# A change to a kernel

A Trainium2 kernel in raw Bass. Each change is traced through the code before it is run; then its result is given, and at the end why.

## The inputs

From the reference program:

~~~python
D_MODEL = 1024
BATCH = 1
SEQ = 1024
DEPTH = 2
N_META = 16
HEAD_DIM = 64
N_HEADS = D_MODEL // HEAD_DIM
N_A_LAYERS = DEPTH // 2
N_B_LAYERS = DEPTH - N_A_LAYERS
DECAY_LORA = 64
ICLR_LORA = 64
VRES_LORA = 32
Q_BLOCK = 128
NORM_EPS = 1e-6
GN_EPS = 64e-5
A_IN_WIDTH = 4 * D_MODEL + DECAY_LORA + ICLR_LORA
kernel_name = "yoco_rwkv7_fox_hybrid"
_drawn_inputs = setup_inputs
def setup_inputs(seed: int = 0) -> dict:
    key = jax.random.key(seed)
    ks = iter(jax.random.split(key, 40))
    D, H, NA, NB = D_MODEL, N_HEADS, N_A_LAYERS, N_B_LAYERS
    def nrm(shape, scale):
        return scale * jax.random.normal(next(ks), shape, jnp.float32)
    def unif(shape):
        return jax.random.uniform(next(ks), shape, jnp.float32, 0.05, 0.95)
    return {
        "x": nrm((BATCH, SEQ, D), 1.0),
        "meta_tokens": nrm((N_META, D), 1.0),
        "a_norm": 1.0 + nrm((NA, D), 0.1),
        "a_w_in": nrm((NA, D, A_IN_WIDTH), D ** -0.5),
        "a_shift_mu": unif((NA, A_IN_WIDTH)),
        "a_vres_down": nrm((NA - 1, D, VRES_LORA), D ** -0.5),
        "a_vres_mu": unif((NA - 1, VRES_LORA)),
        "a_vres_up": nrm((NA - 1, VRES_LORA, D), VRES_LORA ** -0.5),
        "a_vres_bias": 0.5 + nrm((NA - 1, D), 0.1),
        "a_decay_up": nrm((NA, DECAY_LORA, D), 0.5 * DECAY_LORA ** -0.5),
        "a_decay_bias": -0.5 + nrm((NA, D), 0.5),
        "a_iclr_up": nrm((NA, ICLR_LORA, D), ICLR_LORA ** -0.5),
        "a_iclr_bias": nrm((NA, D), 0.1),
        "a_k_k": 0.85 + nrm((NA, D), 0.05),
        "a_k_a": 1.0 + nrm((NA, D), 0.05),
        "a_r_k": nrm((NA, D), 0.1),
        "a_gn_w": 1.0 + nrm((NA, D), 0.1),
        "a_gn_b": nrm((NA, D), 0.02),
        "a_w_out": nrm((NA, D, D), 0.5 * D ** -0.5),
        "kv_norm": 1.0 + nrm((D,), 0.1),
        "kv_w": nrm((D, 2 * D + H), D ** -0.5),
        "kv_f_bias": 3.0 + nrm((H,), 0.5),
        "k_norm": 1.0 + nrm((HEAD_DIM,), 0.1),
        "b_norm": 1.0 + nrm((NB, D), 0.1),
        "b_w_in": nrm((NB, D, 2 * D), D ** -0.5),
        "b_q_norm": 1.0 + nrm((NB, HEAD_DIM), 0.1),
        "b_w_out": nrm((NB, D, D), 0.5 * D ** -0.5),
    }
def setup_inputs(seed=0):
    import zlib
    import numpy as np
    out = dict(_drawn_inputs(seed))
    spreads = {}
    factors = {'meta_tokens': 3.75,
     'a_decay_up': 3.6,
     'a_iclr_bias': 5.31,
     'a_k_k': 8.0,
     'a_k_a': 4.152,
     'a_gn_b': 8.0,
     'kv_norm': 4.775,
     'kv_f_bias': 2.835,
     'k_norm': 8.0,
     'b_norm': 4.862,
     'b_q_norm': 7.581}
    for name, (base, spread) in spreads.items():
        noise = np.random.default_rng([zlib.crc32(name.encode()), seed]).standard_normal(out[name].shape)
        drawn = base * np.exp(spread * noise) if base else spread * noise
        out[name] = __import__('jax').numpy.asarray(drawn.astype(out[name].dtype))
    for name, factor in factors.items():
        out[name] = (out[name] * factor).astype(out[name].dtype)
    return out
~~~

## The kernel

This version passes the check below. Parts that the changes do not touch are left out, as marked.

~~~python
from contextlib import ExitStack
import numpy as np
import concourse.bass as bass
from concourse import mybir
F32 = mybir.dt.float32
F32R = mybir.dt.float32r
BF16 = mybir.dt.bfloat16
ALU = mybir.AluOpType
ACT = mybir.ActivationFunctionType
AX = mybir.AxisListType
P = 128
D = 1024
SEQ = 1024
META = 16
T = SEQ + META
HD = 64
H = D // HD
KO = D // P
SEG = 348
TP = 3 * SEG
CH = 64
NT = 9
OFF = NT * P - T
TW = OFF + TP
LORA = 64
A_COLS = 4 * D + 2 * LORA
RMS_EPS = 1e-6
GN_EPS = 64e-5
KK_FLOOR = 1e-12
C_DECAY = float(np.exp(-0.5)) / 2
LN_SCALE = 2.0 ** 20
MASKED = -1e30
SCALE = HD ** -0.5
(Q_MUR, Q_MUK, Q_MUV, Q_MUZ, Q_DB, Q_IB, Q_KK, Q_KA, Q_RK, Q_GW, Q_GB,
 Q_NR, Q_NK, Q_NV, Q_NZ, Q_HDB, Q_HIB, Q_NKA) = range(18)
NQ = 18
ROW_LORA, ROW_AN, ROW_KVN, ROW_BN, ROW_KN, ROW_QN, NROWS = 88, 89, 97, 105, 113, 114, 115
C_LORA = NQ * KO
C_AN, C_KVN, C_BN, C_KN, C_QN, C_NLORA = (C_LORA + 1, C_LORA + 9, C_LORA + 17, C_LORA + 25,
                                          C_LORA + 26, C_LORA + 27)
NCOLS = C_LORA + 28
# ... lines 42 to 56 left out
        self.proj_done = sem("proj_done")
# ... lines 58 to 152 left out
        self.f_logit = sem("f_logit")
# ... lines 154 to 165 left out
        self.b_done = sem("b_done")
        self.b_evac = sem("b_evac")
# ... lines 168 to 177 left out
        self.smax = sem("smax")
        self.mcol_ready = sem("mcol_ready")
        self.m_row_done = sem("m_row_done")
        self.m_row = sem("m_row")
# ... lines 182 to 199 left out
def build(nc, x, meta, rows, w_in, up, w_out, kv_w, f_bias, b_w_in, b_w_out, ident_d, masks_d, levels_d,
          causal_d, out):
    ctx = ExitStack()
    with ctx:
        def sb(name, shape, dt=F32):
            return ctx.enter_context(nc.sbuf_tensor(name, shape, dt))
        S = Signals(lambda name: ctx.enter_context(nc.semaphore(name)))
        X_LOADED = (S.x_loaded0, S.x_loaded1, S.x_loaded2, S.x_loaded3)
        W_LOADED = (S.w_loaded0, S.w_loaded1)
        O_LOADED, FIN_STORED = (S.o_loaded0, S.o_loaded1), (S.fin_stored0, S.fin_stored1)
        XT_LOADED = (S.xt_loaded0, S.xt_loaded1)
        P_DONE, P_MASKED = (S.p_done0, S.p_done1), (S.p_masked0, S.p_masked1)
        X_DONE, X_COPIED = (S.x_done0, S.x_done1), (S.x_copied0, S.x_copied1)
        H_LOADED, C_ROWS = (S.h_loaded0, S.h_loaded1), (S.c_rows0, S.c_rows1)
        xt_scr = nc.dram_tensor("xt_scr", (P, KO * TP), F32, kind="Internal").ap()
        oa_scr = nc.dram_tensor("oa_scr", (KO, P, TP), F32, kind="Internal").ap()
        ob_scr = nc.dram_tensor("ob_scr", (KO, P, SEQ), F32, kind="Internal").ap()
        c_scr = nc.dram_tensor("c_scr", (H, 2, TP), F32, kind="Internal").ap()
# ... lines 218 to 231 left out
        EPS_RMS, EPS_GN, LN_BACK = (cst[:, i:i + 1] for i in range(3))
# ... lines 233 to 238 left out
        ARENA = 24288
        with nc.sbuf_tensor("arena", [P, ARENA], F32) as arena:
# ... lines 241 to 246 left out
        EXTRA = slice(HD, HD + 3)
        ARENA_B = 13848
        arena_b = sb("arena_b", [P, ARENA_B])
        chi, clo = (a[:, 2:4, :, :].rearrange("p s k c -> p (s k c)")[:, 0:TP] for a in (wh, wl))
        ps = ctx.enter_context(nc.psum_tensor("ps", [P, 8, 512], F32))
        at = [0]
        def carve(n):
            at[0] += n
            assert at[0] <= ARENA, at[0]
            return arena[:, at[0] - n:at[0]]
        def carve_b(n):
            at[0] += n
            assert at[0] <= ARENA_B, at[0]
            return arena_b[:, at[0] - n:at[0]]
# ... lines 261 to 269 left out
        SEG_T = [(0, META + 2 * P)] + [(META + i * P, META + (i + 2) * P) for i in (2, 4, 6)]
        NSEG, SW = len(SEG_T), META + 2 * P
# ... lines 272 to 295 left out
        at[0] = 0
        kb, qb, zb, vb, bsq, brs, zg = (carve_b(TP) for _ in range(7))
        vflat = [carve_b(NT * P).rearrange("p (t x) -> p t x", t=NT) for _ in range(2)]
        pt = [carve_b(512) for _ in range(4)]
        ob, den = carve_b(SEQ), carve_b(SEQ)
        mcol = carve_b(KO)
        mpart = carve_b(3 * KO)
# ... lines 303 to 311 left out
        G = [ps[:, 0:3, 0:SEG], ps[:, 3:6, 0:SEG]]
        GO = [ps[:, 1:4, 0:SEG], ps[:, 4:7, 0:SEG]]
        def seg3(a):
            return a.rearrange("p (c t) -> p c t", c=3)
        def param(c, n=1):
            return params[:, c:c + n]
        def q(i):
            return pp[:, i:i + 1]
        def f32(a):
            return a.bitcast(F32)
        TILE_TOK = [META] + [P] * KO
        TILE_AT = [0] + [META + P * i for i in range(KO)]
        STATS = ((0, 4), (4, NT))
        PARTS_X = [(0, 4), (4, 7), (7, NT)]
        PART_T = [(TILE_AT[a], TILE_AT[b - 1] + TILE_TOK[b - 1]) for a, b in PARTS_X]
        N_XN = len(PARTS_X) * KO
        N_XL = N_XN // 2
        tmp_x = [sq2[i // 2][:, (i % 2) * TP // 2:(i % 2 + 1) * TP // 2] for i in range(4)]
        N_A = 1
        N_AO = N_A + 4 * KO
        N_F = N_AO + KO
        N_B = N_F + 1
        N_BO = N_B + 4 * KO
        A_ORDER = [Q_MUK, Q_MUV, Q_MUR, Q_MUZ]
        UNITS = [(qb_, kt) for qb_ in range(2) for kt in range(4 * qb_ + 5)]
        NU = len(UNITS)
        def unit(w):
            qb_, kt = UNITS[w]
            q0 = max(qb_ * 512, kt * P - META)
            n_q = qb_ * 512 + 512 - q0
            off = META + q0 - kt * P
            return min(P, T - kt * P), q0, n_q, off, max(0, min(P - off, n_q))
        KSEG = [(t, i, 512 * i, min(512 * i + 512, META + (t + 1) * P)) for t in range(KO)
                for i in range(-(-(META + (t + 1) * P) // 512))]
        NS = len(KSEG)
        L_VROW1, L_K, L_SK, L_Q, L_SQ, L_V, L_VROW0, L_Z = 0, 2, 5, 8, 11, 14, 17, 19
        NCH = 22
        B_G, B_SM, B_ST, B_PV = (0, 1), (2, 3), (4, 5), (6, 7)
        def chunk(p, local):
            return NCH * p + NCH - 2 + local
        GROUPS = [(0, 1), (2, 3), (4,), (5, 6), (7, 8), (9, 10), (11, 12), (13,)]
        def proj(j, i, *between):
            return [("proj", j, i, 0), *between, ("proj", j, i, 1)]
        def order(e, more):
            maxima = iter([("smax", 1 - e, i) for i in range(NS)])
            def m(n):
                return [next(maxima) for _ in range(n)]
            fill = [[] for _ in GROUPS]
            if e == 0:
                fill[0] = [("vrow", 1, 0), ("vrow", 1, 1), ("stackk", 1), ("stackq", 1)]
                if more:
                    fill[1] = proj(0, 0)
                    fill[2] = m(2) + proj(0, 1, *m(2))
                    fill[3] = m(2) + proj(0, 2, *m(2))
                    fill[4] = ([("sumsq", 0, i) for i in range(3)] + [("den", 1), ("rsq", 0)] + m(1) + proj(1, 0, *m(2)))
                    fill[5] = [("norm", 0)] + m(2) + proj(1, 1, *m(1))
                    fill[6] = [("maxrow", 1)] + proj(1, 2) + [("gated", 1)]
                    fill[7] = [("gate",)]
                else:
                    fill[1] = [("wsplit",)]
                    fill[2] = m(3)
                    fill[3] = m(3) + [("orow", 0)]
                    fill[4] = m(3) + [("den", 1), ("orow", 1)]
                    fill[5] = m(3) + [("gated", 1), ("orow", 2)]
                    fill[6] = m(2) + [("gate",), ("orow", 3)]
                    fill[7] = [("maxrow", 1)]
            elif more:
                fill[0] = [("sumsq", 1, i) for i in range(3)] + [("den", 0), ("rsq", 1)] + proj(2, 0) + [("stackk", 0)]
                fill[1] = proj(2, 1) + [("norm", 1), ("stackq", 0)]
                fill[2] = proj(2, 2) + [("gated", 0)]
                fill[3] = [("vrow", 0, 0), ("vrow", 0, 1)] + m(2) + proj(3, 0, *m(2))
                fill[4] = m(2) + proj(3, 1, *m(2))
                fill[5] = m(2) + [("proj", 3, 2, 0)] + m(2)
                fill[6] = m(2) + [("wsplit",)]
                fill[7] = [("maxrow", 0), ("proj", 3, 2, 1)]
            else:
                for i in range(3):
                    fill[1 + i] = [("orow", 4 + i)]
                fill[2] = [("den", 0), ("gated", 0)] + fill[2]
            steps = [("scores", e, 0)]
            for g in range(len(GROUPS)):
                steps += fill[g]
                if g + 1 < len(GROUPS):
                    steps += [("scores", e, g + 1)]
                steps += [("weighted", e, g)]
            return steps
        def first_round():
            def of(j):
                return sum([proj(j, i) for i in range(3)], [])
            return (of(0) + [("sumsq", 0, i) for i in range(3)] + [("rsq", 0), ("norm", 0), ("forget",)]
                    + of(1) + [("sumsq", 1, i) for i in range(3)] + [("rsq", 1), ("norm", 1)]
                    + [("stackk", 0)] + proj(2, 0) + proj(2, 1) + [("stackq", 0)] + proj(2, 2)
                    + [("vrow", 0, i) for i in range(2)]
                    + [("smax", 0, i) for i in range(5)] + of(3)
                    + [("smax", 0, i) for i in range(5, NS)] + [("maxrow", 0)])
        LEVELS = 6
        B_SY, B_R, B_P, B_M, B_GA = 0, (1, 2), 3, (4, 5), (6, 7)
        XT_, X_ = 0, 1
# ... lines 410 to 412 left out
        S_COLS, Y_AT, META_AT = slice(0, CH), 4 * CH, 6 * CH
        HALVES = (slice(0, CH), slice(CH, P))
        A_BA, A_BR, A_KA, A_KR = (slice(i * CH, (i + 1) * CH) for i in range(4))
        R_A, R_B, R_K, R_V, R_Q = range(5)
        AFTER_A = 3 * 4 * KO
        def head(e):
            return slice(e * HD, (e + 1) * HD)
        def tiles(s_):
            return [(0, 2 * s_ + 1), (1, 2 * s_ + 2)] + ([(2, 0)] if s_ == 0 else [])
        def blocks(s_):
            return [(2 * j + e, j, e) for j, _ in tiles(s_) for e in range(2)]
        def far(x, c):
            return HALVES[c if x == 0 else 1 - c]
        def p_cols(x, n=1):
            return slice(AT_0 + x * CH, AT_0 + (x + n) * CH)
        def xt_cols(nb, x, n=1):
            return slice(AT_0 + (x - nb) * CH, AT_0 + (x - nb + n) * CH)
        def local_cols(u):
            c0 = (u if u < 3 else 2 - u % 2) * P
            return slice(c0, c0 + P)
        def tiles_before(p, s_):
            return NT * p + (2 * s_ + 1 if s_ else 0)
        def unit_back(p, s_, n):
            return (p, s_ - n) if s_ >= n else (p - 1, s_ - n + NSEG)
        def level(p, s_, l):
            return 3 * (NSEG * p + s_) + l % 3
        PARTS = ((0, 3), (3, 6), (6, KO))
        FRONT_IN = [[("decay",), ("k", 0)],
# ... lines 441 to 447 left out
        FRONT_ONLY = ([("low",)] + FRONT_IN[0] + FRONT_IN[1] + [("first", 2, 0), ("first", 2, 1)] + FRONT_IN[2]
                      + [("first", 3, 0), ("first", 3, 1)] + sum(FRONT_IN[3:6], []) + [("rsqrt",)]
                      + sum(FRONT_IN[6:], []))
        EARLY = [[], [("p", 0)], [("x", 0), ("q",)], [("p", 1)], [("x", 1)], [("p", 2)], [("x", 2)], []]
        LATE = [[("p", 3)], [("x", 3)], [("p", 4)], [("x", 4)], [("p", 5)], [("x", 5)], [("wu",)], [("mm",)]]
        BOTH = [[], [("px", 0, 3)], [("px", 4, 0)], [("px", 1, 4)], [("px", 5, 1)], [("px", 2, 5)], [("wx",)], []]
        CHAIN = [[("chain", 1)], [("chain", 2)], [("chain", 3)], [("y",)], [], [], [], []]
# ... lines 455 to 490 left out
        def last_round_order():
            steps, row = [], 0
            for st_ in round_order(NSEG - 1, True, True, True, False, False):
                steps.append(st_)
                if st_[0] in ("x", "wu"):
                    steps.append(("orow", row))
                    row += 1
            return steps
        def tail_order():
            pieces = [("ao", m, k) for k in range(KO - 1) for m in range(2)]
            steps = []
            for st_ in round_order(1, False, False, True, False, False):
                steps.append(st_)
                if st_[0] in ("chain", "y", "gn1"):
                    steps.append(pieces.pop(0))
            return steps + pieces
        block = ctx.enter_context(nc.Block())
        @block.sync
        def _(sp_):
# ... lines 510 to 519 left out
            def load_w(n, src, slot, wait):
                if wait is not None:
                    sync.wait_ge(S.w_lo, wait)
                    if not isinstance(wait, int):
                        sync.sem_inc(S.w_asked, 1)
                sync.dma_start(wr[:, slot, :, 0:src.shape[2]], src).then_inc(W_LOADED[slot], 16)
# ... lines 526 to 567 left out
            def load_h(m):
                if m >= 2:
                    sync.wait_ge(S.fin_sum, m - 1)
                sync.dma_start(hres[m % 2], xt_scr[:, m * TP + META:m * TP + T]).then_inc(H_LOADED[m % 2], 16)
# ... lines 572 to 602 left out
            def scale_w(slot, gain, loaded, width=P):
                pool.wait_ge(W_LOADED[slot], loaded)
                pool.tensor_tensor(wr[:, slot, :, 0:width], wr[:, slot, :, 0:width],
                                   param(gain, KO).unsqueeze(2).to_broadcast([P, KO, width]),
                                   ALU.mult).then_inc(S.w_scaled, 1)
# ... lines 608 to 679 left out
            def scale_b(q_, j):
                scale_w((N_B + j) % 2, (C_KVN, C_BN)[j % 2], 32 * q_ + 16 * ((N_B + j) // 2 + 1))
# ... lines 682 to 700 left out
            def store_ob(p, e):
                pool.wait_ge(S.o_gated, 2 * p + e + 2)
                pool.dma_start(ob_scr[p][head(e), :], ob[head(e), :]).then_inc(S.ob_stored, 16)
                pool.wait_ge(S.ob_stored, 16 * (2 * p + e) + 16)
                pool.sem_inc(S.ob_free, 1)
# ... lines 706 to 723 left out
        def _(act):
            def split_hi(slot, loaded, scaled, hi_free, width=P, slot_hi=None):
                if scaled is None:
                    act.wait_ge(W_LOADED[slot], loaded)
                else:
                    act.wait_ge(S.w_scaled, scaled)
                if hi_free is not None:
                    act.wait_ge(S.proj_done, hi_free + AFTER_A)
                act.activation(wh[:, slot if slot_hi is None else slot_hi, :, 0:width], wr[:, slot, :, 0:width], ACT.Copy).then_inc(S.w_hi, 1)
            def normalise():
                act.wait_ge(S.h_sumsq, len(PARTS_X) + 1)
                act.activation(seg3(rstd), G[0], ACT.Ln, scale=1.0 / D, bias=EPS_RMS).then_inc(S.h_ln, 1)
                act.wait_ge(S.h_ln, 3)
                act.activation(rstd, rstd, ACT.Exp, scale=-0.5).then_inc(S.h_rstd, 1)
                for k in range(KO):
                    act.wait_ge(S.xn_mul, N_XN + k + 1)
                    act.activation(xh[:, k, :], sq2[k % 2], ACT.Copy).then_inc(S.x_hi, 1)
            def split_a(q_, j, half, after):
                act.wait_ge(W_LOADED[(N_A + j) % 2], 32 * q_ + 16 * ((N_A + j) // 2 + 1))
                if after is not None:
                    act.wait_ge(S.proj_done, after)
                k = slice(4 * half, 4 * half + 4)
                act.activation(wh[:, j, k, :], wr[:, (N_A + j) % 2, k, :], ACT.Copy)\
                    .then_inc(S.w_hi if half else S.w_half, 1)
            def load_x(t):
                act.dma_start(xrow[t], x[(t - 1) * P:t * P, :]).then_inc(X_LOADED[t % 4], 16)
# ... lines 750 to 787 left out
            act.wait_ge(S.proj_done, 1)
            act.activation(mut_lo[:, 2 * SEG + 1:], G[0][:, 2, :], ACT.Copy, scale=param(C_LORA)).then_inc(S.mu_done, 1)
            act.wait_ge(S.shifted, 1)
            for t0, t1 in ((0, SEG_T[0][1]), (SEG_T[0][1], TP)):
                act.activation(lo[0:LORA, t0:t1], lo[0:LORA, t0:t1], ACT.Tanh).then_inc(S.lora_tanh, 1)
            def split_row(r, k):
                act.wait_ge(O_LOADED[k % 2], 16 * (KO // 2 * (r // 2) + k // 2 + 1))
                src = osq[k % 2] if r == 1 else obq[k % 2]
                act.activation(xh[:, k, 0:src.shape[1]], src, ACT.Copy).then_inc(S.x_hi, 1)
            def round_act_a(p, s_, steps):
# ... lines 798 to 806 left out
                def mu(j, name):
                    act.wait_ge(S.proj_done, 4 * F + j + 2)
                    if not begin:
                        act.wait_ge(S.shifted, 4 * F - 4 + j + 2)
                        act.wait_ge(S.mu_done, 4 * F - 4 + j + 2)
                    m = n + 2 if s1 else n
                    act.activation(mut[j][:, 1:m], ps[:, B_GA[(0, 1, 0, 0)[j]], 0:m - 1], ACT.Copy, scale=q(name))\
                        .then_inc(S.mu_done, 1)
                def copy_up(pair):
                    src = upall[:, pair * P:(pair + 1) * P] if isinstance(pair, int) else upall[:, bass.ds(pair * P, P)]
                    act.activation(upf, src, ACT.Copy).then_inc(S.up_copied, 1)
                for st_ in steps:
# ... lines 819 to 873 left out
                    elif kind == "rsqrt":
# ... lines 875 to 878 left out
                        if norm:
                            act.wait_ge(S.kk_guard, F + 1)
                            act.activation(bon_s, bon_s, ACT.Ln, scale=LN_SCALE).then_inc(S.kk_ln, 1)
                        if group:
                            act.wait_ge(S.gn_var, n2 + 1)
# ... lines 884 to 970 left out
            def split_b(p, j):
                act.wait_ge(S.w_scaled, 4 * p + 6 + j)
                act.wait_ge(S.b_done, NCH * p + (15, 20, 25, 31)[j])
                act.activation(wh[:, (N_B + j) % 2, :, :], wr[:, (N_B + j) % 2, :, :], ACT.Copy).then_inc(S.w_hi, 1)
            def round_act(p, steps, c_next):
                first = p < 0
                for st_ in steps:
                    kind = st_[0]
# ... lines 979 to 986 left out
                    elif kind == "orow":
                        if st_[1] == 0:
                            act.wait_ge(S.b_done, NCH * KO - 2)
                        split_row(3, st_[1])
                    elif kind == "proj":
                        j, i, half = st_[1:]
                        n_ = chunk(p, (L_K, L_Q, L_V, L_Z)[j] + i)
                        if i == 0 and j < 3 and half == 0:
                            if first and j == 0:
                                split_hi((N_B + 1) % 2, None, 3, N_B)
                            else:
                                split_b(p, j + 1)
                        if half == 0:
                            continue
                        act.wait_ge(S.b_done, n_ + 1)
                        if i == 0 and not first:
                            if j < 2:
                                act.wait_ge(S.stacked, 10 * p + (6, 10)[j])
                            elif j == 3:
                                act.wait_ge(S.bz_gate, p + 1)
                        bank = i if first and j == 0 else B_G[(i + (L_K, L_Q, L_V, L_Z)[j]) % 2]
                        act.activation((kb, qb, vb, zb)[j][:, i * SEG:(i + 1) * SEG], ps[:, bank, 0:SEG],
                                       ACT.Copy).then_inc(S.b_evac, 1)
                        if i == 2 and j < 2:
                            act.wait_ge(S.b_evac, n_ + 1)
                            if j:
                                act.wait_ge(S.b_done, chunk(p, L_SK) + 3)
                            act.activation(bsq, (kb, qb)[j], ACT.Square).then_inc(S.hn_sq, 1)
                    elif kind == "sumsq":
                        j, i = st_[1:]
                        local = (L_SK, L_SQ)[j] + i
                        n_ = chunk(p, local)
                        act.wait_ge(S.b_done, n_ + 1)
                        if i == 0 and not (first and j == 0):
                            act.wait_ge(S.hn_full, 2 * p + 2 + j)
                        act.activation(brs[:, i * SEG:(i + 1) * SEG], ps[:, B_G[local % 2], 0:SEG], ACT.Ln,
                                       scale=1.0 / HD, bias=EPS_RMS).then_inc(S.b_evac, 1)
                    elif kind == "den":
                        n_ = 2 * (p - st_[1]) + st_[1]
                        if n_ >= 0:
                            act.wait_ge(S.pv_read, 2 * n_ + 2)
                            act.activation(den[head(st_[1]), :], den[head(st_[1]), :], ACT.Ln).then_inc(S.d_ln, 1)
                            if ("rsq", 1 - st_[1]) not in steps:
                                act.wait_ge(S.d_ln, n_ + 1)
                                act.activation(den[head(st_[1]), :], den[head(st_[1]), :], ACT.Exp, scale=-1.0)\
                                    .then_inc(S.d_recip, 1)
                    elif kind == "forget":
                        act.wait_ge(S.f_logit, 1)
                        act.activation(f_a[0:H, :], f_in[0:H, :], ACT.Abs).then_inc(S.f_abs, 1)
                        act.wait_ge(S.f_abs, 1)
                        act.activation(f_a[0:H, :], f_a[0:H, :], ACT.Exp, scale=-1.0).then_inc(S.f_abs, 1)
                        act.wait_ge(S.f_abs, 2)
                        act.activation(f_a[0:H, :], f_a[0:H, :], ACT.Ln, bias=1.0).then_inc(S.f_ln, 1)
                        act.wait_ge(S.c_scaled, 1)
                        act.activation(chi[0:H, :], f_b[0:H, :], ACT.Copy).then_inc(S.c_hi, 1)
                    elif kind == "rsq":
                        j = st_[1]
                        act.wait_ge(S.b_evac, chunk(p, (L_SK, L_SQ)[j]) + 3)
                        act.activation(brs, brs, ACT.Exp, scale=-0.5).then_inc(S.hn_rstd, 1)
                        n_ = 2 * p - 1 + j
                        if ("den", 1 - j) in steps and n_ >= 0:
                            act.wait_ge(S.d_ln, n_ + 1)
                            act.activation(den[head(1 - j), :], den[head(1 - j), :], ACT.Exp, scale=-1.0)\
                                .then_inc(S.d_recip, 1)
                    elif kind == "stackk":
                        e = st_[1]
                        q_ = p + 1 - e
                        d = slice(e * HD, (e + 1) * HD)
                        if first:
                            act.wait_ge(S.setup_bp, 8)
                            act.wait_ge(S.c_stored, 32)
# ... lines 1058 to 1060 left out
                    elif kind == "stackq":
# ... lines 1062 to 1065 left out
                        act.activation(qa[e][d, :], qb[d, :], ACT.Copy).then_inc(S.st_hi, 1)
                    elif kind == "vrow":
                        e, i = st_[1:]
                        local = (L_VROW0, L_VROW1)[e] + i
                        act.wait_ge(S.b_done, chunk(p, local) + 1)
                        if p + e > 0:
                            act.wait_ge(S.pv_done, NU * (2 * p + 1 - e))
                        c = slice(e * HD, (e + 1) * HD)
                        bank = ps[:, B_G[local % 2], :]
                        if i == 0:
                            act.activation(vflat[e][:, 0:7, c], bank[:, 0:7 * HD].rearrange("p (t c) -> p t c", c=HD),
                                           ACT.Copy).then_inc(S.b_evac, 1)
                        else:
                            act.activation(vflat[e][:, 7, c], bank[:, 0:HD], ACT.Copy)
                            act.activation(vflat[e][0:META, 8, c], bank[0:META, HD:2 * HD], ACT.Copy)\
                                .then_inc(S.b_evac, 1)
                    elif kind == "gate":
                        act.wait_ge(S.o_gated, 2 * p + 1)
                        act.wait_ge(S.b_evac, chunk(p - 1, L_Z) + 3)
                        act.activation(zg, zb, ACT.Tanh, scale=0.5).then_inc(S.bz_tanh, 1)
                    elif kind == "maxrow":
                        e = st_[1]
                        q_ = p + 1 - e
                        for a in range(2):
                            act.wait_ge(S.m_row_done, 4 * q_ + 2 * e + a + 1)
                            act.activation(qb2[e][HD:HD + 1, META + a * 512:META + (a + 1) * 512], ps[0:1, B_SM[a], :],
                                           ACT.Copy, scale=-1.0).then_inc(S.m_row, 1)
                    elif kind == "scores":
                        e, g = st_[1:]
                        for i, w in enumerate(GROUPS[g]):
                            n_k, q0, n_q, _, _ = unit(w)
                            n_ = NU * (2 * p + e) + w
                            act.wait_ge(S.st_done, n_ + 1)
                            if n_ >= 4:
                                act.wait_ge(S.pv_done, n_ - 3)
                            act.activation(pt[n_ % 4][0:n_k, 0:n_q], ps[0:n_k, B_ST[i], 0:n_q], ACT.Exp,
                                           scale=SCALE).then_inc(S.p_exp, 1)
                    elif kind == "weighted":
# ... lines 1104 to 1106 left out
                        if kt == 4 * qb_ + 4:
# ... lines 1108 to 1112 left out
                            act.wait_ge(S.pv_done, NU * (2 * p + e) + w + 1)
                            act.activation(den[b, c], ps[o, B_PV[qb_], :], ACT.Copy).then_inc(S.pv_read, 1)
            round_act(-1, first_round(), [c_scr[0], None])
            split_b(0, 0)
# ... lines 1117 to 1133 left out
        def _(dve):
            def split_lo(slot, n, width=P, raw=None):
                dve.wait_ge(S.w_hi, n + 1)
                dve.tensor_tensor(wl[:, slot, :, 0:width], wr[:, slot if raw is None else raw, :, 0:width],
                                  f32(wh[:, slot, :, 0:width]), ALU.subtract).then_inc(S.w_lo, 1)
            def normalise():
                dve.wait_ge(S.h_rstd, 3)
                def lo(k):
                    dve.wait_ge(S.x_hi, N_XN + KO + k + 1)
                    dve.tensor_tensor(xl[:, k, :], sq2[k % 2], f32(xh[:, k, :]), ALU.subtract).then_inc(S.x_lo, 1)
                for k in range(KO):
                    if k >= 2:
                        lo(k - 2)
                        dve.wait_ge(S.x_lo, N_XL + KO + k - 1)
                    dve.tensor_tensor(sq2[k % 2], h_t[:, k, :], rstd, ALU.mult).then_inc(S.xn_mul, 1)
                lo(KO - 2)
                lo(KO - 1)
            def row_diag(t):
                n = TILE_TOK[t]
                dve.tensor_scalar(diag[t][0:n, 0:n], ident[0:n, 0:n], row_stat[0:n, t:t + 1], None, ALU.mult)\
                    .then_inc(S.x_diag, 1)
            def x_normed(i):
                c, k = i // KO, i % KO
                t0, t1 = PART_T[c]
                dve.wait_ge(S.h_sumsq, c + 1)
                if i >= 4 and i % 2:
                    dve.wait_ge(S.setup_pool, 6 + (i - 4) // 2 + 1)
                elif i >= 4:
                    dve.wait_ge(S.x_lo, (i - 4) // 2 + 1)
                dve.scalar_tensor_tensor(tmp_x[i % 4][:, 0:t1 - t0], h_t[:, k, t0:t1], param(C_AN + k),
                                         ps[:, 4 + c, 0:t1 - t0], ALU.mult, ALU.mult).then_inc(S.xn_mul, 1)
            def x_low(i):
                (t0, t1), k = PART_T[i // KO], i % KO
                dve.wait_ge(S.x_hi, i + 1)
                dve.tensor_tensor(xl[:, k, t0:t1], tmp_x[i % 4][:, 0:t1 - t0], f32(xh[:, k, t0:t1]), ALU.subtract)\
                    .then_inc(S.x_lo, 1)
# ... lines 1170 to 1240 left out
            def split_lo_a(q_, j, half):
                k = slice(4 * half, 4 * half + 4)
                if half:
                    dve.wait_ge(S.w_hi, 4 * q_ + N_A + j + 1)
                else:
                    dve.wait_ge(S.w_half, 4 * q_ + j + 1)
                lo_ = dve.tensor_tensor(wl[:, j, k, :], wr[:, (N_A + j) % 2, k, :], f32(wh[:, j, k, :]), ALU.subtract)
                if half:
                    lo_.then_inc(S.w_lo, 1)
# ... lines 1250 to 1259 left out
            def split_row(r, k):
                dve.wait_ge(S.x_hi, N_XN + KO * (r - 1) + k + 1)
                src = osq[k % 2] if r == 1 else obq[k % 2]
                dve.tensor_tensor(xl[:, k, 0:src.shape[1]], src, f32(xh[:, k, 0:src.shape[1]]), ALU.subtract)\
                    .then_inc(S.x_lo, 1)
# ... lines 1265 to 1275 left out
                def shift(out_, j, keep):
                    dve.wait_ge(S.mu_done, 4 * F + j + 2)
                    c = slice(2, n + 2) if s1 else slice(0, n)
                    dve.scalar_tensor_tensor(out_, ps[:, B_GA[(0, 1, 0, 0)[j]], c], q(keep), mut[j][:, c],
                                             ALU.mult, ALU.add).then_inc(S.shifted, 1)
                def start_pair():
                    dve.tensor_copy(gp[:, :], pp[:, Q_GW:Q_GW + 2]).then_inc(S.gn_params, 1)
# ... lines 1283 to 1355 left out
                        def mask(lo_, hi_):
                            m = masks[:, lo_:hi_].unsqueeze(1).unsqueeze(1).to_broadcast([P, 2, nj, hi_ - lo_])
                            return dve.tensor_tensor(am[:, :, j0:j0 + nj, lo_:hi_], got[:, :, :, lo_:hi_], m, ALU.mult)
# ... lines 1359 to 1474 left out
            g = G[N_F % 2]
            dve.tensor_scalar(seg3(f_in[0:H, :]), g[0:H], fb_in[0:H, :], None, ALU.add).then_inc(S.f_logit, 1)
            dve.memset(vflat[0][:, :, HD:], 1.0).then_inc(S.setup_b, 1)
            dve.memset(vflat[1][:, :, 0:HD], 1.0).then_inc(S.setup_b, 1)
# ... lines 1479 to 1482 left out
            def round_dve(p, steps):
                for st_ in steps:
# ... lines 1485 to 1496 left out
                    elif kind == "forget":
                        dve.wait_ge(S.f_logit, 1)
                        dve.wait_ge(S.f_abs, 1)
                        dve.tensor_scalar(f_in[0:H, :], f_in[0:H, :], 0.0, None, ALU.min).then_inc(S.f_min, 1)
# ... lines 1501 to 1535 left out
                    elif kind == "smax":
# ... lines 1537 to 1540 left out
                        dve.tensor_reduce(mpart[:, 3 * t + part:3 * t + part + 1], ps[:, B_SM[i % 2], 0:k1 - k0],
                                          AX.X, ALU.max).then_inc(S.smax, 1)
                        if i == NS - 1:
                            dve.wait_ge(S.smax, base + NS)
                            dve.tensor_reduce(mcol, mpart.rearrange("p (t i) -> p t i", i=3), AX.X, ALU.max)\
                                .then_inc(S.mcol_ready, 1)
# ... lines 1547 to 1557 left out
                    elif kind == "gated":
                        b, q_ = head(st_[1]), p - st_[1]
                        n_ = 2 * q_ + st_[1]
                        if n_ >= 0:
                            dve.wait_ge(S.d_recip, n_ + 1)
                            dve.wait_ge(S.pv_free, 2 * n_ + 2)
                            dve.scalar_tensor_tensor(ob[b, :], ob[b, :], 0.5, den[b, :], ALU.mult, ALU.mult)\
                                .then_inc(S.o_scaled, 1)
                            dve.wait_ge(S.o_scaled, n_ + 1)
                            dve.wait_ge(S.bz_gate, q_ + 1)
                            dve.tensor_tensor(ob[b, :], ob[b, :], zg[b, META:T], ALU.mult).then_inc(S.o_gated, 1)
# ... lines 1569 to 1586 left out
        def _(pe):
            def products(group, slot, width=P, segs=3, seg=SEG, channels=range(KO)):
                for c in range(segs):
                    acc = group[0:width, c, 0:seg]
                    t = slice(c * seg, (c + 1) * seg)
                    for k in channels:
                        pe.matmul(acc, wh[:, slot, k, 0:width], xh[:, k, t], start=(k == 0), stop=False)
                        pe.matmul(acc, wl[:, slot, k, 0:width], xh[:, k, t], start=False, stop=False)
                        mm = pe.matmul(acc, wh[:, slot, k, 0:width], xl[:, k, t], start=False, stop=(k == KO - 1))
                return mm
            def over(group, lhs, src):
                for c in range(3):
                    mm = pe.matmul(group[:, c, :], lhs, src[:, c * SEG:(c + 1) * SEG], start=True, stop=True)
                return mm
            pe.wait_ge(S.consts_loaded, 96)
            pe.transpose(ps[:, 7, 0:NROWS], prow[0:NROWS, :], ident[0:NROWS, 0:NROWS]).then_inc(S.param_tr, 1)
            def spread(c):
                a, b = PARTS_X[c]
                pe.wait_ge(S.x_diag, 4 if c == 0 else NT)
                for t in range(a, b):
                    n, t0 = TILE_TOK[t], TILE_AT[t] - TILE_AT[a]
                    mm = pe.matmul(ps[:, 4 + c, t0:t0 + n], all_ones[0:n, :], diag[t][0:n, 0:n], start=True, stop=True,
                                   skip_group_check=True)
                mm.then_inc(S.h_sumsq, 1)
# ... lines 1611 to 1638 left out
            def round_pe_a(p, s_, steps):
# ... lines 1640 to 1651 left out
                p_even, p_odd = (ps[:, b, 0:n + 2 if s1 else n] for b in B_GA)
                def product(j, bank, part):
                    if part == 0:
                        pe.wait_ge(S.w_lo, 4 * q_ + N_A + j + 2)
                    t = slice(t0 - 2 if s1 else t0, t1)
                    for k in range(*PARTS[part]):
                        pe.matmul(bank, wh[:, j, k, :], xh[:, k, t], start=(k == 0), stop=False)
                        pe.matmul(bank, wl[:, j, k, :], xh[:, k, t], start=False, stop=False)
                        mm = pe.matmul(bank, wh[:, j, k, :], xl[:, k, t], start=False, stop=(k == KO - 1))
                    if part == 2:
                        mm.then_inc(S.proj_done, 1)
# ... lines 1663 to 1679 left out
                def x_ready(l):
                    h = l // 3
                    pu, su = (early, late)[h]
                    pe.wait_ge(P_MASKED[h], level(pu, su, l) + 1)
                    if l == 1:
                        pe.wait_ge(X_COPIED[0], level(pu, su, 0) + 1)
                    if l == 3 and has_early:
                        pe.wait_ge(S.ar_masked, 5 * p + s_ + 2)
                    elif l > 3 and has_early:
                        pe.wait_ge(X_COPIED[0], level(*early, l - 4) + 1)
                    elif h == 0 and has_late:
                        pe.wait_ge(X_COPIED[1], level(*late, l) + 1)
                def wu_ready():
                    pe.wait_ge(X_COPIED[1], level(*late, LEVELS - 1) + 1)
                    pe.wait_ge(S.q_copied, n1 + 1)
                    if has_early:
                        pe.wait_ge(P_MASKED[0], level(*early, 2) + 1)
                def p_seed(nb):
                    pe.matmul(ps[:, B_P, 0:nb * CH], identb[:, :],
                              identc[:, :].unsqueeze(1).to_broadcast([P, nb, CH]), start=True, stop=False,
                              skip_group_check=True)
                def p_block(l, block):
                    x, j, e = block
                    pu, su = (early, late)[l // 3]
                    for c, hc in enumerate(HALVES):
                        to = p_banks[far(x, c), p_cols(x)] if l else ps[hc, B_P, x * CH:(x + 1) * CH]
                        mm = pe.matmul(to, am2[su % 2][hc, e, j, A_BA], xs2[su % 2][hc, X_, x, :] if l else ident[hc, hc],
                                       start=(l > 0), stop=True, skip_group_check=True)
                    return mm
# ... lines 1709 to 1721 left out
                def x_block(l, block):
                    x, h = block[0], l // 3
                    su = (early, late)[h][1]
                    for c, hc in enumerate(HALVES):
                        r = far(x, c)
                        mm = pe.matmul(x_banks[hc, p_cols(x)], xs2[su % 2][r, XT_, x, :], pm2[h][r, x, :], start=True,
                                       stop=True, skip_group_check=True)
                    return mm
                def q_block(block):
                    x, j, e = block
                    for hc in HALVES:
                        mm = pe.matmul(ps[hc, B_R[0], x * CH:(x + 1) * CH], am[hc, e, j, A_KA],
                                       rows_sb[hc, j, R_V, head(e)], start=True, stop=True, skip_group_check=True)
                    return mm
# ... lines 1736 to 2037 left out
            for k in range(KO):
# ... lines 2039 to 2042 left out
                for i in range(3):
                    t = slice(i * SEG, (i + 1) * SEG)
                    pe.matmul(G[0][:, i, :], wh[:, N_B % 2, k, :], xh[:, k, t], start=(k == 0), stop=False)
                    pe.matmul(G[0][:, i, :], wl[:, N_B % 2, k, :], xh[:, k, t], start=False, stop=False)
                    mm = pe.matmul(G[0][:, i, :], wh[:, N_B % 2, k, :], xl[:, k, t], start=False, stop=(k == KO - 1))
                    if k == KO - 1:
                        mm.then_inc(S.b_done, 1)
            def round_pe(p, steps):
                first = p < 0
                for st_ in steps:
                    kind = st_[0]
                    if first and st_[0:2] == ("proj", 0):
                        continue
                    if kind in ("proj", "sumsq", "vrow"):
                        j, i = st_[1:3]
                        local = {"proj": (L_K, L_Q, L_V, L_Z), "sumsq": (L_SK, L_SQ), "vrow": (L_VROW0, L_VROW1)}[kind][j] + i
                        bank = ps[:, B_G[local % 2], :]
                        if st_[3:] != (1,):
                            pe.wait_ge(S.b_evac, chunk(p, local) - 1)
                    if kind == "proj":
                        slot = (N_B + j) % 2
                        if i == 0 and st_[3] == 0:
                            pe.wait_ge(S.w_lo, 4 * p + 4 + N_B + j + 2)
                        t = slice(i * SEG, (i + 1) * SEG)
                        half = st_[3]
                        for k in range(4 * half, 4 * half + 4):
                            pe.matmul(bank[:, 0:SEG], wh[:, slot, k, :], xh[:, k, t], start=(k == 0), stop=False)
                            pe.matmul(bank[:, 0:SEG], wl[:, slot, k, :], xh[:, k, t], start=False, stop=False)
                            mm = pe.matmul(bank[:, 0:SEG], wh[:, slot, k, :], xl[:, k, t], start=False,
                                           stop=(k == KO - 1))
                        if half:
                            mm.then_inc(S.b_done, 1)
                    elif kind == "sumsq":
                        if i == 0:
                            pe.wait_ge(S.hn_sq, 2 * p + 3 + j)
                        pe.matmul(bank[:, 0:SEG], head_ones[:, :], bsq[:, i * SEG:(i + 1) * SEG], start=True, stop=True)\
                            .then_inc(S.b_done, 1)
                    elif kind == "vrow":
                        d = slice(j * HD, (j + 1) * HD)
                        if i == 0:
                            pe.wait_ge(S.b_evac, chunk(p - j, L_V) + 3)
                        pe.sem_inc(S.begun, 1)
                        for t in range(7) if i == 0 else range(7, NT):
                            n_k, c0 = min(P, T - t * P), (t - 7 * i) * HD
                            mm = pe.transpose(bank[0:n_k, c0:c0 + HD], vb[d, t * P:t * P + n_k], ident[d, d])
                        mm.then_inc(S.b_done, 1)
                    elif kind == "smax":
                        e, i = st_[1:]
                        q_ = p + 1 - e
                        base = NS * (2 * q_ + e)
                        t, _, k0, k1 = KSEG[i]
                        bank = ps[:, B_SM[i % 2], :]
                        if i == 0:
                            pe.wait_ge(S.stacked, 10 * q_ + 5 * e + 3)
                            pe.wait_ge(C_ROWS[e], 16 * q_ + 16)
                            if not first:
                                pe.wait_ge(S.m_row, 4 * q_ + 2 * e)
                        elif i >= 2:
                            pe.wait_ge(S.smax, base + i - 1)
                        m0 = META + t * P
                        mm = pe.matmul(bank[:, 0:k1 - k0], qc2[e][0:HD + 3, m0:m0 + P], kb2[e][0:HD + 3, k0:k1],
                                       start=True, stop=(k1 <= m0), skip_group_check=True)
                        if k1 > m0:
                            c0 = max(m0, k0)
                            mm = pe.matmul(bank[:, c0 - k0:k1 - k0], identb[:, :], causal[:, P + c0 - m0:P + k1 - m0],
                                           start=False, stop=True, skip_group_check=True)
                        mm.then_inc(S.smax_done, 1)
                    elif kind == "maxrow":
                        e = st_[1]
                        pe.wait_ge(S.mcol_ready, 2 * (p + 1 - e) + e + 1)
                        for a in range(2):
                            for t in range(4):
                                mm = pe.transpose(ps[0:1, B_SM[a], t * P:(t + 1) * P], mcol[:, 4 * a + t:4 * a + t + 1],
                                                  ident[:, :])
                            mm.then_inc(S.m_row_done, 1)
                    elif kind == "scores":
                        e, g = st_[1:]
                        n0 = NU * (2 * p + e) + GROUPS[g][0]
                        if g == 0:
                            pe.wait_ge(S.m_row, 4 * p + 2 * e + 2)
                            pe.wait_ge(S.stacked, 10 * p + 5 * e + 5)
                        if n0:
# ... lines 2125 to 2137 left out
                    elif kind == "weighted":
                        e, g = st_[1:]
                        for w in GROUPS[g]:
                            qb_, kt = UNITS[w]
                            n_k, q0, n_q, _, _ = unit(w)
                            n_ = NU * (2 * p + e) + w
                            pe.wait_ge(S.p_exp, n_ + 1)
                            if w == 0:
                                pe.wait_ge(S.b_evac, chunk(p - 1 + e, (L_VROW0, L_VROW1)[e]) + 2)
                            if kt == 0 and 2 * p + e:
                                for sem in (S.pv_free, S.pv_read):
                                    pe.wait_ge(sem, 2 * (2 * p + e) + qb_ - 1)
                            pe.matmul(ps[:, B_PV[qb_], q0 - 512 * qb_:512], vflat[e][0:n_k, kt, :],
                                      pt[n_ % 4][0:n_k, 0:n_q], start=(kt == 0), stop=(kt == 4 * qb_ + 4),
                                      skip_group_check=True).then_inc(S.pv_done, 1)
            round_pe(-1, first_round())
# ... lines 2154 to 2158 left out
            def back(m):
                pe.wait_ge(S.fin_sum, m + 1)
                if m >= 2:
                    pe.wait_ge(S.fin_evac, m - 1)
                for t in range(KO):
                    mm = pe.transpose(ps[:, 4 + 2 * (m % 2) + t // 4, (t % 4) * P:(t % 4 + 1) * P],
                                      fin[m % 2][:, t * P:(t + 1) * P], ident[:, :])
                mm.then_inc(S.fin_tr, 1)
            def bank_pair(m):
                return ps[:, 2 * (m % 2):2 * (m % 2) + 2, :]
# ... lines 2169 to 2182 left out
def kernel(**inputs):
# ... lines 2184 to 2186 left out
    rows = np.concatenate(
# ... lines 2188 to 2190 left out
        + [a["a_shift_mu"][0][4 * D:].reshape(1, P), a["a_norm"][0].reshape(-1, P),
           a["kv_norm"].reshape(-1, P), a["b_norm"][0].reshape(-1, P),
           np.tile(a["k_norm"], 2)[None], np.tile(a["b_q_norm"][0], 2)[None]], axis=0)
# ... lines 2194 to 2196 left out
    masks = np.tile(np.concatenate([strict, upto, strict, upto], axis=1), (2, 1)).astype(np.float32)
# ... lines 2198 to 2201 left out
    levels = np.concatenate([np.tile(m[:CH, :CH], (2, 1)) for m in lev], axis=1).astype(np.float32)
# ... lines 2203 to 2214 left out
    for name, v in arrays.items():
        v = np.ascontiguousarray(v)
        feeds[f"in_{name}"] = v
        aps[name] = nc.dram_tensor(f"in_{name}", v.shape, mybir.dt.from_np(v.dtype), kind="ExternalInput").ap()
    aps["out"] = nc.dram_tensor("out_0", (SEQ, D), F32, kind="ExternalOutput").ap()
# ... lines 2220 to 2223 left out
~~~

## The check

Each version is built for the chip and then run in the instruction-level simulator with its race detector on. The run must end, and the outputs must be finite and agree with the reference within bounds. A version can fail by a data race, a semaphore race, a deadlock, NaN or inf, wrong values, a read of memory that it has not written, or a refusal by the build. The simulator fills memory that was never written with NaN and refuses most reads of bytes that still belong to an earlier tile.

## Change 1, to the kernel above

~~~diff
--- before.py
+++ after.py
@@ -350,6 +350,9 @@
         def chunk(p, local):
             return NCH * p + NCH - 2 + local
         GROUPS = [(0, 1), (2, 3), (4,), (5, 6), (7, 8), (9, 10), (11, 12), (13,)]
+        def sumsq_bank(i, n_):
+            return B_SM[i] if i < 2 else B_G[n_ % 2]
+        M_FIRST = 8
         def proj(j, i, *between):
             return [("proj", j, i, 0), *between, ("proj", j, i, 1)]
         def order(e, more):
@@ -363,7 +366,7 @@
                     fill[1] = proj(0, 0)
                     fill[2] = m(2) + proj(0, 1, *m(2))
                     fill[3] = m(2) + proj(0, 2, *m(2))
-                    fill[4] = ([("sumsq", 0, i) for i in range(3)] + [("den", 1), ("rsq", 0)] + m(1) + proj(1, 0, *m(2)))
+                    fill[4] = ([("sumsq", 0, i) for i in range(3)] + [("den", 1), ("rsq", 0)] + proj(1, 0, *m(2)) + m(1))
                     fill[5] = [("norm", 0)] + m(2) + proj(1, 1, *m(1))
                     fill[6] = [("maxrow", 1)] + proj(1, 2) + [("gated", 1)]
                     fill[7] = [("gate",)]
@@ -1019,7 +1022,7 @@
                         act.wait_ge(S.b_done, n_ + 1)
                         if i == 0 and not (first and j == 0):
                             act.wait_ge(S.hn_full, 2 * p + 2 + j)
-                        act.activation(brs[:, i * SEG:(i + 1) * SEG], ps[:, B_G[local % 2], 0:SEG], ACT.Ln,
+                        act.activation(brs[:, i * SEG:(i + 1) * SEG], ps[:, sumsq_bank(i, local), 0:SEG], ACT.Ln,
                                        scale=1.0 / HD, bias=EPS_RMS).then_inc(S.b_evac, 1)
                     elif kind == "den":
                         n_ = 2 * (p - st_[1]) + st_[1]
@@ -2056,8 +2059,8 @@
                     if kind in ("proj", "sumsq", "vrow"):
                         j, i = st_[1:3]
                         local = {"proj": (L_K, L_Q, L_V, L_Z), "sumsq": (L_SK, L_SQ), "vrow": (L_VROW0, L_VROW1)}[kind][j] + i
-                        bank = ps[:, B_G[local % 2], :]
-                        if st_[3:] != (1,):
+                        bank = ps[:, sumsq_bank(i, local) if kind == "sumsq" else B_G[local % 2], :]
+                        if kind == "vrow" or kind == "proj" and st_[3] == 0 and (i or j not in (1, 2)):
                             pe.wait_ge(S.b_evac, chunk(p, local) - 1)
                     if kind == "proj":
                         slot = (N_B + j) % 2
@@ -2075,6 +2078,12 @@
                     elif kind == "sumsq":
                         if i == 0:
                             pe.wait_ge(S.hn_sq, 2 * p + 3 + j)
+                            if not first and j == 0:
+                                pe.wait_ge(S.smax, NS * (2 * p + 1) + M_FIRST)
+                            elif not first:
+                                pe.wait_ge(S.m_row, 4 * p + 4)
+                            elif j == 0:
+                                pe.wait_ge(S.f_logit, 1)
                         pe.matmul(bank[:, 0:SEG], head_ones[:, :], bsq[:, i * SEG:(i + 1) * SEG], start=True, stop=True)\
                             .then_inc(S.b_done, 1)
                     elif kind == "vrow":
@@ -2099,6 +2108,10 @@
                                 pe.wait_ge(S.m_row, 4 * q_ + 2 * e)
                         elif i >= 2:
                             pe.wait_ge(S.smax, base + i - 1)
+                        if e == 0 and i == 0:
+                            pe.wait_ge(S.b_evac, chunk(p, L_SQ) + 2)
+                        elif e == 1 and i == M_FIRST and p < KO - 1:
+                            pe.wait_ge(S.b_evac, chunk(p, L_SK) + 2)
                         m0 = META + t * P
                         mm = pe.matmul(bank[:, 0:k1 - k0], qc2[e][0:HD + 3, m0:m0 + P], kb2[e][0:HD + 3, k0:k1],
                                        start=True, stop=(k1 <= m0), skip_group_check=True)
~~~

### Trace

1. The hunks in diff order.
 - New `sumsq_bank`: parts 0 and 1 go to `B_SM` banks 2 and 3, part 2 stays in `B_G`. `M_FIRST = 8` is added.
 - `fill[4]` of `order(0, more)`: one `smax` moves from before `proj(1, 0)` to after it.
 - ACT `sumsq` reads the new bank.
 - PE: bank choice for `sumsq`. The `b_evac` wait is dropped for every `sumsq` and for `proj` part 0 with j = 1 or 2.
 - PE `sumsq` part 0 gains waits on `smax`, `m_row` or `f_logit`.
 - PE `smax` gains `b_evac` waits at (e=0, i=0) and (e=1, i=8).

2. Numbers. `KSEG` has ceil((144, 272, 400, 528, 656, 784, 912, 1040)/512) = 1+1+1+2+2+2+2+3 = 14 entries, so NS = 14. Chunk n = 22p + 20 + local, and `b_evac` ≥ n-1 means chunks up to n-2 are read out. The printed increments of `b_evac` are all on ACT, in step order, and ACT is strict FIFO. Banks by local are now: K 2, 3, 4 in 0, 1, 0; SK 5, 6, 7 in 2, 3, 1; Q 8, 9, 10 in 0, 1, 0; SQ 11, 12, 13 in 2, 3, 1; V 14, 15, 16 in 0, 1, 0; vrow0 17, 18 in 1, 0; Z 19, 20, 21 in 1, 0, 1. PE and ACT both call `sumsq_bank(i, local)`, so they agree.

3. Is the dropped `b_evac` wait needed by `sumsq` part 2 in bank 1? The previous user of bank 1 is K part 1 (local 3). Part 0 still has `pe.wait_ge(S.hn_sq, 2 * p + 3 + j)`. ACT issues that Square only after `act.wait_ge(S.b_evac, n_ + 1)` with n_ the chunk of local 4, so locals 2 to 4 are read out. For j = 1 the same chain covers locals 8 to 10, and bank 1's last user is local 9. Closed by `hn_sq`, which also orders the writes of `bsq`.

4. Does `proj` Q part 0 (local 8, bank 0) lack a wait? Bank 0 was last used by local 4 (in `first_round` by local 2), which PE already knows is read out through `hn_sq`, since `sumsq` 0 precedes `proj(1, 0)` in both `fill[4]` and `first_round`. V part 0 (local 14, bank 0) follows local 10 in the same way. Q part 1 (local 9, bank 1) keeps `b_evac` ≥ n-1, which covers local 7, the `sumsq` part in bank 1. V part 1 (local 15) covers local 13. Later chunks (17 behind 15, 18 behind 16, 19 behind 17) keep their waits. No bank 0 or 1 conflict remains.

5. The first round, p = -1. K was made in `G[0]`, banks 0, 1, 2, and ACT reads `bank = i`. `sumsq` 0 part 0 overwrites bank 2, where K part 2 sat; `hn_sq` ≥ 1 follows all three copies. Bank 3: the forget logits are in `G[N_F % 2]`, with N_F = 1 + 32 + 8 = 41, so `G[1]`, banks 3, 4, 5. DVE reads them in the instruction that increments `f_logit`. The added `pe.wait_ge(S.f_logit, 1)` stands ahead of the bank 3 write. That DVE instruction is before the printed definition of `round_dve`, so it does not depend on any `sumsq`.

6. First round, `sumsq` 1 on banks 2 and 3: no added wait for j = 1. It waits for `hn_sq` ≥ 2. ACT performs that second Square after Q's copies, and its `b_evac` wait (local 10) is cumulative over locals 5 and 6. Both banks are read out. The following `smax` 0 waits `b_evac` ≥ chunk(-1, 11) + 2 = 11, which is chunks 0 to 10, locals up to 12. Part 1 of the maxima (bank 3) comes after it in PE order. Closed.

7. Middle round, p = 0, `order(0, True)`. Maxima issued before `fill[4]`: 4 in `fill[2]`, 4 in `fill[3]`, so i = 0..7. Base is 14(2·0+1) = 14. The added wait is `smax` ≥ 14 + 8 = 22, meaning DVE has finished i = 6 (bank 2) and i = 7 (bank 3). Would 8 be off by one? The count after reduction i is base + i + 1 = 22 for i = 7, so it is exact. The iterator total is 8 + 3 in `fill[4]` + 3 in `fill[5]` = 14, so it neither runs out nor leaves one over.

8. The next maximum, i = 8, is in bank 2 inside `proj(1, 0)`. It waits `b_evac` ≥ chunk(0, 5) + 2 = 27, so chunks 0..26 are out, and 26 is local 6. Both `sumsq` banks are free; i = 9 in bank 3 inherits it. The open Q accumulation is in bank 0, and the Trainium skill's PSUM page confines `first_mm` clearing to the output's own 2 KiB bank, so the interleaved `start=True` in banks 2 and 3 does not disturb it.

9. `sumsq` 1 in `order(1, True)`. All fourteen maxima of e = 1 and the `maxrow` transposes have used banks 2 and 3. The added `m_row` ≥ 4p + 4 equals the count after ACT copied a = 1 for e = 1 (4q + 2e + 2). This covers the transposes' readers and, through `mcol_ready`, the maxima. The next `smax` 0 sits in `fill[3]`, q_ = p + 1, and waits `b_evac` ≥ chunk(p, 11) + 2, covering locals 11 and 12. At p = 6, the last such round, the formula is unchanged.

10. Last pair, p = 7. `order(0, False)` has no `sumsq`, and the guard `p < KO - 1` drops the i = 8 wait, whose count 22·7 + 27 = 181 would otherwise need chunks that are never made. `order(1, False)` has neither maxima nor `sumsq`. No starvation there.

11. Can a new wait close a cycle? PE at `sumsq` 0 needs DVE's i = 7, which is earlier in the same step list and whose producer PE already issued. PE at i = 8 needs ACT's readout of parts 0 and 1; these precede `den`, `rsq` and the next projection on ACT, and need `b_done` from matmuls already issued plus the existing `hn_full`. `m_row` needs ACT's `maxrow`, placed in the preceding order. Parts of `round_dve` are left out, but every printed dependency points backwards in the list.

12. Could three engines meet on one bank? ACT's `sumsq` read of bank 2 lies between PE's wait for DVE's i = 6 and PE's i = 8, which DVE must see before reading again. ACT and DVE are separated through PE. The Trainium skill's PSUM page makes even two reads in one bank and quadrant a collision, and this chain prevents that. Widths are 348 fp32 (1392 bytes), inside a bank; each `sumsq` is `start=True, stop=True`, so it overwrites.

13. Forecast. The riskiest new access is `sumsq` 0 in banks 2 and 3 in mid-sequence of the maxima. It is closed ahead by `pe.wait_ge(S.smax, NS * (2 * p + 1) + M_FIRST)` and behind by `pe.wait_ge(S.b_evac, chunk(p, L_SK) + 2)`. The values and their order are otherwise unchanged, so the version is expected to pass.

Verdict before the run: it passes the check (chance of passing: 91 in 100).

### Result

The version passed the check.

## Why change 1 passed

A near version failed with a data race:

~~~text
PsumBankConflict: PSUM bank conflict (core 0): PE WRITE(ps) and the earlier DVE READ(ps) both use PSUM bank 3, partitions 0-31, and nothing orders them: the earlier instruction is DVE instruction #1495 and engine PE is only synchronized with DVE instructions through #1494.
[cut]
~~~

From that version to this one:

~~~diff
--- before.py
+++ after.py
@@ -2083,4 +2083,6 @@
                             elif not first:
                                 pe.wait_ge(S.m_row, 4 * p + 4)
+                            elif j == 0:
+                                pe.wait_ge(S.f_logit, 1)
                         pe.matmul(bank[:, 0:SEG], head_ones[:, :], bsq[:, i * SEG:(i + 1) * SEG], start=True, stop=True)\
                             .then_inc(S.b_done, 1)
~~~

The weakest place is the first round. The logits sit in `G[N_F % 2]`, N_F = 1 + 32 + 8 = 41, so `G[1]`, banks 3 to 5, and DVE reads them in the instruction with `.then_inc(S.f_logit, 1)`. The change makes `sumsq_bank(1, ...)` bank 3, so PE's second K sum now writes there. `hn_sq` orders PE only behind ACT, not behind that DVE read. The added `elif j == 0: pe.wait_ge(S.f_logit, 1)` does.

The near version differs only by that branch. Its message names a PE write and a DVE read on bank 3, partitions 0-31, with PE synchronised one DVE instruction short. It does not print the source lines; the logit read (`g[0:H]`, 16 partitions) is the likely partner, since restoring this one wait clears the error.

In the earlier kernel `sumsq` used banks 0 and 1, and the first printed round write to bank 3 was a maximum, behind `stacked` and `C_ROWS` (rows that likely derive from the logits).

The deciding rule is in the Trainium skill's PSUM page and the message: two engines on one bank and quadrant need an order. Later rounds hold by the waits on `smax`, `m_row` and the two `b_evac` counts.

On a chip. No chip run of this version is shown, and a pass in the simulator leaves that open.

The trace in hindsight. The forecast was right. Step 5 decided it: it places the logits in banks 3, 4, 5 and closes the bank 3 write with `f_logit`, the wait whose absence broke the near version. Recounted: chunk(-1, 11) + 2 = 11, chunk(0, 5) + 2 = 27, 14 + 8 = 22, maxima 4 + 4 + 3 + 3 = 14, and 181 against the 176 chunks made by then at p = 7. Steps 7, 11 and 12 lean on DVE's `smax` waits, and step 11 also on other parts of `round_dve`, which are left out; the pass settles in the simulator that no cycle or bank conflict arises there.

To carry over. When a change moves a matmul output to another PSUM bank, list every earlier reader of that bank on each engine, one-off setup reads before the first round included, and find the wait that orders each one.
